# A change to a kernel

A Trainium2 kernel in raw Bass. Each change is traced through the code before it is run; then its result is given, and at the end why.

## The inputs

From the reference program:

~~~python
D_MODEL = 1024
BATCH = 1
SEQ = 256
DEPTH = 2
CTX_LEN = 256
GRID_W = 64
HEAD_DIM = 64
ROPE_THETA = 10000.0
Q_BLOCK = 128
A_HEADS = 8
A_KV_HEADS = 2
W_HEADS = 8
W_KV_HEADS = 2
WINDOW = 128
SSM_HEADS = 16
SSM_HEAD_DIM = 64
SSM_INNER = SSM_HEADS * SSM_HEAD_DIM
SSM_GROUPS = 2
SSM_STATE = 128
SSM_CONV = 3
SSM_CONV_CH = SSM_INNER + 2 * SSM_GROUPS * SSM_STATE
SSM_CHUNK = 128
N_BRANCH = 3
IN_SPLITS = (A_HEADS * HEAD_DIM, A_KV_HEADS * HEAD_DIM, A_KV_HEADS * HEAD_DIM,
             W_HEADS * HEAD_DIM, W_KV_HEADS * HEAD_DIM, W_KV_HEADS * HEAD_DIM,
             SSM_INNER, SSM_CONV_CH, 2 * SSM_HEADS, N_BRANCH * D_MODEL)
IN_PROJ_WIDTH = sum(IN_SPLITS)
N_EXPERTS = 64
TOP_K = 8
N_EXPERT_GROUPS = 8
TOPK_GROUPS = 4
D_EXPERT = 256
D_SHARED = 256
ROUTED_SCALE = 2.5
MOE_BLOCK = 128
EPS = 1e-6
kernel_name = 'hybrid_gqa_ssd_swa_moe_dit'
~~~

The reference program's inputs, by name, type and shape:

~~~text
x: float32 [1, 256, 1024]
c: float32 [1, 1024]
ctx: float32 [1, 256, 1024]
c_ctx: float32 [1024]
w_ada: float32 [2, 1024, 6144]
b_ada: float32 [2, 6144]
g_mix_pre: float32 [2, 1024]
g_mix_post: float32 [2, 1024]
g_ffn_pre: float32 [2, 1024]
g_ffn_post: float32 [2, 1024]
w_in: float32 [2, 1024, 7200]
g_q_a: float32 [2, 64]
g_k_a: float32 [2, 64]
sink_w: float32 [2, 8]
ssm_conv_w: float32 [2, 3, 1536]
ssm_conv_b: float32 [2, 1536]
ssm_dt_bias: float32 [2, 2, 16]
ssm_a_log: float32 [2, 2, 16]
ssm_d: float32 [2, 16]
ssm_norm: float32 [2, 1024]
w_br_a: float32 [2, 512, 1024]
w_br_w: float32 [2, 512, 1024]
w_br_s: float32 [2, 1024, 1024]
w_out: float32 [2, 1024, 1024]
w_router: float32 [2, 1024, 64]
b_router: float32 [2, 64]
we_gate: float32 [2, 64, 1024, 256]
we_up: float32 [2, 64, 1024, 256]
we_down: float32 [2, 64, 256, 1024]
ws_gate: float32 [2, 1024, 256]
ws_up: float32 [2, 1024, 256]
ws_down: float32 [2, 256, 1024]
~~~

## The kernel

This version passes the check below. Parts that the changes do not touch are left out, as marked.

~~~python
import numpy as np
from contextlib import ExitStack
import concourse.bass as bass
from concourse import mybir
F32 = mybir.dt.float32
ALU = mybir.AluOpType
ACT = mybir.ActivationFunctionType
AX = mybir.AxisListType
P = 128
D = 1024
KD = D // P
DEPTH = 2
LAT_TILES, CTX_TILES = 2, 2
TILES = LAT_TILES + CTX_TILES
TOK = TILES * P
SEG = LAT_TILES * P
HD = 64
HEADS, KV = 8, 2
# ... lines 19 to 22 left out
N_EXP, D_EXP = 64, 256
EPS = 1e-6
NEG = -1.0e30
SCALE = HD ** -0.5
ROUTED_SCALE = 2.5
TOP_K = 8
# ... lines 29 to 32 left out
HALF = P // 2
STATIC = 4
SINGLES = ((0, 34), (4, 8))
# ... lines 36 to 43 left out
XSTEPS = 11
X0 = 3
# ... lines 46 to 56 stand in the diff
C_ID, C_UT, C_LT, C_NA, C_NB, C_COS, C_SIN, C_TRI8, C_IOTA, C_TOKV, C_KROW, C_KCOL, C_THR, C_EID, C_COL, C_ONE, C_MOD, C_QUARTER, C_END = (
# ... lines 58 to 83 stand in the diff
    a, b = SINGLES[l]
    if l == 0:
# ... lines 86 to 88 left out
    return sum(slot in slots and b == 0 for _, slots, b in moe_steps(l)) + (slot == 2)
def constants():
# ... lines 91 to 117 left out
    half = HD // 2
# ... lines 119 to 128 left out
def ring_jobs():
    jobs, ends = [], [0]
# ... lines 131 to 147 left out
def build(nc, a, cst_d, out):
    jobs, ring_ends = ring_jobs()
    job_at = {j: i for i, j in enumerate(jobs)}
    out_tiles = [TILES, LAT_TILES]
    before = BEFORE
    ctx = ExitStack()
    with ctx:
        top = [nc.sbuf_base + 31 & ~31]
        def at(name, shape, offset, dt=F32):
            return nc.alloc_sbuf_tensor_at(name, shape, dt, offset=offset)
        def region(nbytes):
            o = top[0]
            top[0] += nbytes + 31 & ~31
            return o
        sems = {}
        def instance(name):
# ... lines 164 to 171 left out
            if stem[:-1].endswith("norm"):
                both = before[stem[:-1]]
                return stem[:-1], (both if l == "_1" else 0) + (both // 2 if stem[-1] == "1" else 0)
            return stem, before[stem] if l == "_1" else 0
        def sem(name):
            name = instance(name)[0]
            if name not in sems:
                sems[name] = ctx.enter_context(nc.semaphore(name))
            return sems[name]
        def stage(name, value):
            return sem(name), value + instance(name)[1]
        x = at("x", [P, TILES, D], region(TILES * D * 4))
        r_ring = region(RING * KD * NCH * 4)
        ring = at("ring", [P, RING, KD, NCH], r_ring)
        r_qT = region(10 * TOK * 4)
        bcc = at("bcc", [P, 4, TOK], region(4 * TOK * 4))
# ... lines 188 to 195 stand in the diff
        mT = at("mT", [P, KD, TOK], r_bc)
        cst = at("cst", [P, C_END], region(C_END * 4))
        r_qk = region(TILES * 1536 * 4)
# ... lines 199 to 208 left out
        xp = [at(f"xp{i}", [P, 2, SEG + 2], r_qT + i * XPB) for i in range(2)]
        cacc = at("cacc", [P, 2, TOK], r_qT + 2 * XPB)
        cu = at("cu", [P, 2, TOK], r_qT + 2 * XPB + 2 * TOK * 4)
        r_mod = r_qT + KD * TOK * 4
# ... lines 213 to 218 stand in the diff
        r_xs = region(TILES * SI * 4)
        xs = at("xs", [P, TILES, SI], r_xs)
        ysT = at("ysT", [P, KD, TOK], r_bc)
# ... lines 222 to 240 left out
        hgT = at("hgT", [P, 2, 2, P], r_t + 2 * D_EXP * 4)
# ... lines 242 to 269 left out
        dsk = at("dsk", [P, SH], region(64))
        brt = at("brt", [P, N_EXP], region(256))
        crow = at("crow", [4 * CONV_T + KD, P], region(512))
        ccol = at("ccol", [P, 4 * CONV_T + KD], region((4 * CONV_T + KD) * 4))
# ... lines 274 to 283 stand in the diff
        tsbq = at("tsbq", [N_EXP, QUARTERS, QUARTERS, P // QUARTERS], r_mvf)
# ... lines 285 to 289 left out
        place = at("place", [P, 2], region(32))
        stat = at("stat", [P, 8, 64], region(8 * 64 * 4))
        cT = at("cT", [P, 16], region(64))
        r_crw = region(512)
# ... lines 294 to 299 stand in the diff
        he_d = nc.dram_tensor("h_extra", (TOK, ROW - D), F32, kind="Internal").ap()
        modp_d = nc.dram_tensor("modulation_products", (2 * DEPTH, QUADS, 3, 2, D), F32, kind="Internal").ap()
        mod_d = nc.dram_tensor("modulation", (2 * DEPTH, 6 * D), F32, kind="Internal").ap()
        y_d = nc.dram_tensor("routed_rows", (TOK * TOP_K, D), F32, kind="Internal").ap()
        ident = cst[:, C_ID:C_ID + P]
# ... lines 305 to 311 left out
        wgu = [sem(f"gate_up_loaded{i}_0") for i in range(EXP_SLOTS)]
        wdn = [sem(f"down_loaded{i}_0") for i in range(EXP_SLOTS)]
# ... lines 314 to 316 left out
            return comb[b], stage(f"comb{b}_{l}", 16 * (u // ROW_SLOTS[l] + 1))
# ... lines 318 to 330 stand in the diff
            return mcol[:, s * KD + k:s * KD + k + 1]
        def normed_rows(t):
            return (hn if t < 2 else hn_late)[:, t % 2, :]
        def list_column(l, i):
            ranks, _, b = moe_steps(l)[i]
            alone, pairs, late = list_places(l)
# ... lines 337 to 345 left out
        def quarter_column(i):
            ranks, _, b = moe_steps(0)[i]
# ... lines 348 to 401 left out
        def ring_source(j):
            l, kind, n = jobs[j]
            rows = lambda w, c: w[:, c:c + NCH].rearrange("(k p) n -> p k n", p=P)
            if kind in ("ada0", "ada1"):
                return rows(a["w_ada"][l], (3 * D if kind == "ada1" else 0) + n * NCH)
            if kind in ("xbc", "qkv", "z", "gate"):
                base = {"xbc": COL_XBC, "qkv": COL_QKV, "z": COL_Z, "gate": COL_GATE}[kind]
                return rows(a["w_in"][l], base + n * NCH)
            if kind == "br" and n < 4:
                w = a[("w_br_a", "w_br_w")[n // 2]][l][:, (n % 2) * NCH:(n % 2 + 1) * NCH]
                return [(slice(g * HD, (g + 1) * HD), w[g * GQ * HD:(g + 1) * GQ * HD, :].rearrange("(h d) n -> d h n", d=HD)) for g in range(KV)]
# ... lines 413 to 418 stand in the diff
            j = job_at[(l, kind, n)]
# ... lines 420 to 427 left out
            def mark(self, ins, s=None):
                s = s if s is not None else self.own
                self.n[s.name] = self.n.get(s.name, 0) + 1
                ins.then_inc(s, 1)
            def run(self, ins, s=None):
                s = s if s is not None else self.own
                self.mark(ins, s)
                self.eng.wait_ge(s, self.n[s.name])
        block = ctx.enter_context(nc.Block())
        @block.sync
        def _(sp):
            def load_ring(j):
                if j >= RING:
                    sp.wait_ge(*last_use(j - RING))
                src = ring_source(j)
# ... lines 443 to 449 stand in the diff
            def load_down(slot, wd):
                load_weight(slot, 2, wd, D, wdn[slot])
            def expert(l, e):
                return [a[n][l, bass.ds(e, 1)].rearrange("o r n -> (o r) n") for n in ("we_gate", "we_up", "we_down")]
            sp.dma_start(cst[:, :], cst_d[:, 0:C_END]).then_inc(cond, 16)
            sp.dma_start(crw[0:8, :], a["c"].rearrange("o (k p) -> (o k) p", p=P)).then_inc(cond, 16)
            sp.dma_start(crw[8:16, :], a["c_ctx"].rearrange("(k p) -> k p", p=P)).then_inc(cond, 16)
            sp.dma_start(x[:, 0:LAT_TILES, :], a["x"][0].rearrange("(t p) d -> p t d", p=P)).then_inc(sem("x_loaded"), 16)
# ... lines 458 to 465 stand in the diff
                sp.wait_ge(sem("mod_written"), 16 * sets_before(l + 1))
                load_gate_up(2, a["ws_gate"][l], a["ws_up"][l])
                load_down(2, a["ws_down"][l])
                for j in range(ring_ends[l + 1] - RING, ring_ends[l + 1]):
                    sp.wait_ge(*last_use(j))
                steps = moe_steps(l)
                user = {}
                for i, (ranks, slots, block_) in enumerate(steps):
# ... lines 474 to 476 left out
                    if i == (STATIC, STATIC // 2)[l]:
                        sp.wait_ge(*stage(f"order_ready_{l}", 1))
                    ids = [r if r < STATIC else sp.value_load(xl[0:1, ORDER + r:ORDER + r + 1], min_val=0, max_val=N_EXP - 1) for r in ranks]
                    ws = [expert(l, e) for e in ids]
# ... lines 481 to 487 stand in the diff
                        if s in user:
# ... lines 489 to 496 stand in the diff
                n = sp.value_load(xl[0:1, X_COUNT:X_COUNT + 1], min_val=0, max_val=MAX_EXTRA[l])
                if l + 1 < DEPTH:
                    sp.wait_ge(*stage(f"mm_down_{l}", max(user[0], user[1]) + 1))
                    for j in range(ring_ends[l + 1], ring_ends[l + 1] + RING):
                        load_ring(j)
                sp.wait_ge(*stage(f"mm_down_{l}", len(steps)))
                with sp.Fori(0, extra_groups(l)) as o:
                    with sp.If(o * XG < n):
                        with sp.Fori(0, XG) as k:
                            j = o * XG + k
                            with sp.If(j < n):
                                e = sp.value_load(xl[0:1, bass.ds(j + X_EXPERT, 1)], min_val=0, max_val=N_EXP - 1)
                                sp.wait_ge(sem(f"x_step_{l}"), j * XSTEPS + (X0 - XSTEPS + 9))
                                for i, w in enumerate(expert(l, e)):
                                    load_weight(2, i, w, D if i == 2 else D_EXP, sem(f"x_weights_{l}"))
                                sp.wait_ge(sem(f"x_step_{l}"), j * XSTEPS + (X0 + 9))
                                sp.sem_inc(sem("sync_passed"), 1)
            sp.wait_ge(phase, 2 * len(PHASES))
            sp.dma_start(out[0].rearrange("(t p) d -> p t d", p=P), x[:, 0:LAT_TILES, :]).then_inc(sem("out_written"), 16)
            sp.wait_ge(sem("out_written"), 16)
        @block.gpsimd
        def _(pool):
            def rows(dst, src):
                pool.dma_start(dst, src).then_inc(param, 16)
            def dispatch(l):
                nt = out_tiles[l]
                def write_rows(t):
                    pool.wait_ge(*stage(f"hn_norm1_{l}", t + 1))
                    pool.dma_start((h_d if l else hq_d)[t * P:(t + 1) * P, 0:D], normed_rows(t)).then_inc(sem(f"h_written{t % 2}_{l}"), 16)
# ... lines 526 to 531 stand in the diff
                for i in range(XG_SLOTS):
                    nc.gpsimd.memset(xg[i][:, :], 0.0).then_inc(sem(f"rows_zeroed_{l}"), 1)
# ... lines 534 to 538 left out
                steps = moe_steps(l)
# ... lines 540 to 565 left out
                    gather(i)
                for i in range(len(steps)):
# ... lines 568 to 575 stand in the diff
                pool.wait_ge(*stage(f"list_ready_{l}", 1))
# ... lines 577 to 606 left out
            def mod_params(m):
                l, half = m // 2, m % 2
                if m:
                    pool.wait_ge(sem("mod_written"), 16 * m)
                pool.wait_ge(sem("mod_cleared"), m + 1)
                for s in range(2):
                    for v_ in range(3):
                        r = v_ * 16 + s * 8
                        pool.dma_start(mbias[r:r + 8, :], a["b_ada"][l, (half * 3 + v_) * D:(half * 3 + v_ + 1) * D].rearrange("(r p) -> r p", p=P))\
                            .then_inc(sem("mod_params"), 16)
                    for i, n in enumerate((("g_mix_pre", "g_mix_post"), ("g_ffn_pre", "g_ffn_post"))[half]):
                        r = 16 * (i + 1) + s * 8
                        pool.dma_start(mgain[r:r + 8, :], a[n][l].rearrange("(r p) -> r p", p=P)).then_inc(sem("mod_params"), 16)
            def mod_sums(m, chunks, rows):
                for n in chunks:
# ... lines 622 to 634 stand in the diff
                lo, hi = (0, 4 * D) if part == 0 else (4 * D, 6 * D)
                dst = bc1 if part == 0 else bc[:, 2:3]
                pool.dma_start(dst.rearrange("p v s n -> p (v s n)"), mod_d[m, lo:hi].partition_broadcast(P))\
                    .then_inc(sem(("mod_loaded", "gate_loaded")[part]), 16)
            def layer_params(l):
# ... lines 640 to 645 left out
                rows(brt[:, :], a["b_router"][l].partition_broadcast(P))
                rows(wdt[:, :, :], a["w_in"][l][:, COL_DT:COL_DT + 32].rearrange("(k p) n -> p k n", p=P))
            def norm_weight(l):
                rows(crow[48:56, :], a["ssm_norm"][l].rearrange("(k p) -> k p", p=P))
# ... lines 650 to 656 stand in the diff
                    mod_load(2 * l, 1)
                pool.wait_ge(phase, phase_start(l, "inproj"))
                for h in range(HEADS + KV):
# ... lines 660 to 666 stand in the diff
                pool.wait_ge(phase, phase_start(l, "attn"))
# ... lines 668 to 680 left out
        def _(pe):
            def mms(o, pairs, start=True, stop=True):
                for i, (lt, rh) in enumerate(pairs):
                    last = nc.tensor.matmul(o, lt, rh, start=start and i == 0, stop=stop and i == len(pairs) - 1)
                return last
# ... lines 686 to 690 left out
            nc.tensor.transpose(ps[:, 0, 0:16], crw[:, :], cst[0:16, C_ID:C_ID + 16]).then_inc(sem("mm_cond"), 1)
            pe.wait_ge(sem("cond_silu"), 2)
            pe.wait_ge(sem("banks_cleared"), 1)
            for l in range(DEPTH):
                nt = out_tiles[l]
                def mod_chunk(m, n):
                    w, ready = chunk(m // 2, f"ada{m % 2}", n)
                    pe.wait_ge(*ready)
                    bank = 7 - n % 2 if m == 0 else 7
                    done = 6 * m + n - (1 if m == 0 else 0)
                    if done > 0:
                        pe.wait_ge(sem("ev_mod"), done)
                    for k in range(KD):
                        j = k % QUADS
                        last = nc.tensor.matmul(ps[j * QCOLS:j * QCOLS + 2, bank, :], cT[:, k::8], w[:, k, :], start=k < QUADS, stop=k >= KD - QUADS)
                    last.then_inc(sem("mm_ada"), 1)
                def param_columns(l):
# ... lines 708 to 716 stand in the diff
                    for b in range(2):
                        u = 2 * t + b
                        if u >= 2:
                            pe.wait_ge(*stage(f"ev_{kind}_{l}", u - 1))
# ... lines 721 to 731 stand in the diff
                    if ct >= 2:
# ... lines 733 to 771 left out
                        pe.wait_ge(sem("ev_mod"), 6)
# ... lines 773 to 797 left out
                def scores(u):
# ... lines 799 to 803 left out
                    for g in range(KV):
                        part = slice(g * HD, (g + 1) * HD)
# ... lines 806 to 882 left out
                def outputs(u):
                    t, g = u // SG, u % SG
                    pe.wait_ge(*stage(f"masked_{l}", u + 1))
                    for p in range(4):
                        for i in range(2):
                            for h in (2 * p, 2 * p + 1):
                                c = (g * 8 + h) * HD
                                rows_, w = ((xs[:, t, c:c + HD], pup), (xdb[:, u % 2, h * HD:(h + 1) * HD], pex))[i]
# ... lines 891 to 918 left out
                for bn in range(6):
                    b, n = bn // 2, bn % 2
# ... lines 921 to 927 stand in the diff
                    pe.wait_ge(*g_ready)
# ... lines 929 to 931 left out
                    for t in range(nt):
                        if u >= 2:
                            pe.wait_ge(*stage(f"gated_{l}", u - 1))
                        mms(ps[:, u % 2, :], [(hT[:, k, t * P:(t + 1) * P], wg[:, k, :]) for k in range(KD)]).then_inc(sem(f"mm_gate_{l}"), 1)
# ... lines 936 to 1030 left out
                steps = moe_steps(l)
# ... lines 1032 to 1037 left out
                def gate_up(par, slots, bank=2, ks=range(KD)):
                    w = P // len(slots)
                    for k in ks:
# ... lines 1041 to 1047 stand in the diff
                    for n in range(2):
# ... lines 1049 to 1055 stand in the diff
                    for k in blocks:
                        m = nc.tensor.transpose(ps[:, k // 4, k % 4 * P:(k % 4 + 1) * P], xg[i % XG_SLOTS][:, k:D:KD], ident)
# ... lines 1058 to 1066 left out
                def do_gu(i):
# ... lines 1068 to 1073 left out
                    gate_up(i % 2, steps[i][1]).then_inc(sem(f"mm_gu_{l}"), 1)
# ... lines 1075 to 1154 left out
                for t in range(nt):
                    if t:
                        pe.wait_ge(*stage(f"combined_{l}", 3 * t))
                    for j in range(2):
                        rows_, landed = row_piece(l, t, 2 * j)
# ... lines 1160 to 1171 left out
        def _(act):
# ... lines 1173 to 1177 left out
            nc_a.activation(cT[:, :], cT[:, :], ACT.Copy).then_inc(sem("cond_silu"), 1)
            act.sem_inc(sem("cond_silu"), 1)
            for l in range(DEPTH):
                nt = out_tiles[l]
                def end():
                    act.wait_ge(do.own, do.n.get(do.own.name, 0))
# ... lines 1184 to 1192 stand in the diff
                def norm_squares(half, t, l=l):
                    if half:
                        act.wait_ge(*stage(f"xup_out_{l}", t + 1))
                    elif l:
                        act.wait_ge(*stage(f"xup_post_{l - 1}", t + 1))
                    do.run(nc_a.activation((junk_out if half else junk_in)[:, :], x[:, t, :], ACT.Square, accum_out=stat[:, 0, 16 + t:17 + t]), sem(f"sq_norm{half}_{l}"))
                def norm_root(half, t, l=l):
                    act.wait_ge(*stage(f"inv_norm{half}_{l}", t + 1))
                    do.run(nc_a.activation(stat[:, 2, 16 + t:17 + t], stat[:, 1, 16 + t:17 + t], ACT.Sqrt), sem(f"rstd_norm{half}_{l}"))
                def norm_turned(half, t, l=l):
                    for b in range(2):
                        u = 2 * t + b
                        act.wait_ge(*stage(f"mm_norm{half}_{l}", u + 1))
                        if half == 0 and l:
                            s = 0 if t < LAT_TILES else 1
                            for i in range(4):
                                k = 4 * b + i
                                ins = nc_a.activation(hT[:, k, t * P:(t + 1) * P], ps[:, u % 2, i * P:(i + 1) * P], ACT.Identity,
                                                      scale=scale_column(s, k), bias=shift_column(s, k))
                                do.mark(ins, sem(f"ev_norm0_{l}") if i == 3 else None)
                            continue
                        do.run(nc_a.activation(hT[:, 4 * b:4 * b + 4, t * P:(t + 1) * P],
                                               ps[:, (2 if half else 0) + u % 2, :].rearrange("p (k n) -> p k n", n=P), ACT.Copy), sem(f"ev_norm{half}_{l}"))
# ... lines 1216 to 1218 left out
                def post_tile(name, t, src, junk_):
                    if name == "post":
                        act.wait_ge(*stage(f"combined_{l}", 3 * (t + 1)))
                    do.run(nc_a.activation(junk_[:, :], src[:, t, :], ACT.Square, accum_out=stat[:, 0, t:t + 1]), sem(f"sq_{name}_{l}"))
                    act.wait_ge(*stage(f"inv_{name}_{l}", t + 1))
                    do.run(nc_a.activation(stat[:, 2, t:t + 1], stat[:, 1, t:t + 1], ACT.Sqrt), sem(f"rstd_{name}_{l}"))
                if l == 0:
# ... lines 1226 to 1241 stand in the diff
                for ct in range(CONV_T + 1):
                    if l == 0 and ct in (8, CONV_T):
                        mod_evac(0, 4 if ct == 8 else 5)
# ... lines 1245 to 1258 left out
                def evac_qT(t):
                    nonlocal e
                    for ty in range(2):
                        for part in range(2):
                            if part == 0 and not has_q(l, t):
                                continue
                            if l == 0 and e == 0:
                                act.wait_ge(sem("mod_written"), 16)
# ... lines 1267 to 1295 left out
                for i in range(len(units) + 1):
                    if i < len(units):
# ... lines 1298 to 1303 left out
                        for g in range(KV):
                            do.mark(nc_a.activation(pr[:, 2 * (i % 2) + g, 0:n], ps[:, 2 * (i % 2) + g, 0:n], ACT.Exp, bias=stat[:, 3, col + g:col + g + 1],
                                                    scale=SCALE, accum_out=stat[:, 4, col + g:col + g + 1]), sem(f"prob_{l}"))
# ... lines 1307 to 1340 left out
                for u in range(nt * SG):
# ... lines 1342 to 1344 left out
                    two = ps[:, 1 + 2 * (u % 2):3 + 2 * (u % 2), :].rearrange("p a (h n) -> p (a h) n", n=P)
# ... lines 1346 to 1418 left out
                steps = moe_steps(l)
# ... lines 1420 to 1457 left out
                act.wait_ge(*stage(f"ev_ya_{l}", len(steps)))
# ... lines 1459 to 1475 left out
        def _(dve):
            do = Steps(dve, sem("dve_order"))
# ... lines 1478 to 1480 left out
            for l in range(DEPTH):
# ... lines 1482 to 1489 stand in the diff
                    do.run(v.tensor_tensor(mparts[r, 0, :], mparts[r, 0, :], mgain[r, :], ALU.mult), sem("mod_done"))
                def clear_gains():
                    do.run(v.memset(mgain[:, :], 1.0), sem("mod_cleared"))
# ... lines 1493 to 1501 left out
                def norm_inverse(half, t, l=l):
                    dve.wait_ge(*stage(f"sq_norm{half}_{l}", t + 1))
                    inverse_of(16 + t, D, sem(f"inv_norm{half}_{l}"))
                def norm_rows(half, t, l=l):
                    s, row = 0 if t < LAT_TILES else 1, normed_rows(t)
                    dve.wait_ge(*stage(f"rstd_norm{half}_{l}", t + 1))
                    if half == 0:
                        do.run(v.tensor_scalar(row, x[:, t, :], stat[:, 2, 16 + t:17 + t], None, ALU.mult), sem(f"hn_norm0_{l}"))
                        return
                    dve.wait_ge(sem("mod_loaded"), 16 * (l + 1))
# ... lines 1512 to 1520 stand in the diff
                    inverse_of(t, D, sem(f"inv_{name}_{l}"))
                    dve.wait_ge(*stage(f"rstd_{name}_{l}", t + 1))
                    dve.wait_ge(sem("gate_loaded"), 16 * (2 * l + 1 + (name == "post")))
                    do.run(v.scalar_tensor_tensor(tmp[:, :], src[:, t, :], stat[:, 2, t:t + 1], bc[:, 2, s, :], ALU.mult, ALU.mult))
                    do.run(v.tensor_tensor(x[:, t, :], x[:, t, :], tmp[:, :], ALU.add), sem(f"xup_{name}_{l}"))
                if l == 0:
                    clear_gains()
                    dve.wait_ge(cond, 48)
# ... lines 1529 to 1542 stand in the diff
                dve.wait_ge(phase, phase_start(l, "inproj"))
                for i in range(2):
# ... lines 1545 to 1549 left out
                for ct in range(CONV_T):
# ... lines 1551 to 1558 left out
                    do.run(v.scalar_tensor_tensor(o, src[:, :, 2:SEG + 2], wcol(2), o, ALU.mult, ALU.add), sem(f"conv_{l}"))
# ... lines 1560 to 1585 left out
                def rope(t, ty):
# ... lines 1587 to 1612 left out
                        do.mark(v.tensor_tensor(qd, qs, q4(rt[:, 0:512]), ALU.add) if t < LAT_TILES else v.tensor_copy(qd, qs))
# ... lines 1614 to 1620 stand in the diff
                    w = (10 - h0) * HD
                    src = qk[:, t, h0 * HD:640]
# ... lines 1623 to 1628 left out
                    do.run(v.reciprocal(stat[:, 1, tile], stat[:, 0, tile]), sem(f"inv_qk_{l}"))
# ... lines 1630 to 1641 left out
                for i in range(len(units) + 2):
                    if i < len(units):
# ... lines 1644 to 1646 left out
                        two = lambda r: stat[:, r, col:col + KV]
# ... lines 1648 to 1718 left out
                            dve.wait_ge(sem("mod_written"), 16 * (2 * l + 2))
# ... lines 1720 to 1849 left out
                def list_round(r, s=None):
                    top, rows = tsb[:, HALF + r * TOP_K:HALF + (r + 1) * TOP_K], vrank[:, 0:nt * P]
# ... lines 1852 to 1868 left out
                alone, pairs, late = list_places(l)
# ... lines 1870 to 1873 left out
                for first, stop, col in pairs:
                    cols = slice(col, col + (stop - first) // 2)
# ... lines 1876 to 1889 left out
                steps = moe_steps(l)
# ... lines 1891 to 1901 left out
                def stage_rows(i):
# ... lines 1903 to 1905 left out
                    for j, r in enumerate(ranks):
                        rows = slice(j * h, (j + 1) * h)
# ... lines 1908 to 1921 left out
                for i in range(len(steps)):
# ... lines 1923 to 1946 left out
                    if i == LIST_STEP[l] + 1:
                        dve.wait_ge(*stage(f"mm_all_lists_{l}", 1))
                        cols = slice(0, nt * N_EXP)
# ... lines 1950 to 1983 left out
                def add_rows(t, j):
                    rows_, landed = row_piece(l, t, 2 * j + 1)
# ... lines 1986 to 2119 left out
          'w_router', 'b_router', 'we_gate', 'we_up', 'we_down', 'ws_gate', 'ws_up', 'ws_down']
# ... lines 2121 to 2127 stand in the diff
        arrays[f"in_{name}"] = v
# ... lines 2129 to 2135 left out
~~~

## The check

Each version is built for the chip and then run in the instruction-level simulator with its race detector on. The run must end, and the outputs must be finite and agree with the reference within bounds. A version can fail by a data race, a semaphore race, a deadlock, NaN or inf, wrong values, a read of memory that it has not written, or a refusal by the build. The simulator fills memory that was never written with NaN and refuses most reads of bytes that still belong to an earlier tile.

## Change 1, to the kernel above

~~~diff
--- before.py
+++ after.py
@@ -46,11 +46,10 @@
 NCH = 512
 COL_XBC, COL_DT, COL_QKV, COL_Z, COL_GATE = 2560, 4096, 0, 1536, 4128
 RING = 3
-EXP_SLOTS = 5
-SLOT_ORDER = (0, 1, 3, 2, 4)
-DMA_SCRATCH = 4096
+EXP_SLOTS = 4
 QUADS, QCOLS = 4, 32
 QUARTERS = 4
+FIRST_ON_ACT = ((6, 1), (7, 0), (7, 1))
 GATHERED = (16 * (QUARTERS + 1), 16)
 X_GATHERED = (32, 16)
 LOOP_SEMS = ("x_step", "x_gath", "x_scat", "x_weights", "x_staged")
@@ -58,26 +57,23 @@
     0, 128, 256, 384, 512, 640, 768, 896, 960, 1025, 1029, 1093, 1094, 1102, 1103, 1107, 1108, 1109, 1110)
 def moe_steps(l):
     one = lambda r, s: ((r,), (s,), 0)
+    two = lambda r, s: ((r, r + 1), (s, s + 1), 0)
     if l == 0:
         steps = [one(r, s) for r, s in enumerate((0, 1, 3, 2))]
         singles = [r for r in range(STATIC, SINGLES[0][1]) if r != TWICE[0]]
         singles.insert(22, TWICE[0])
-        n = STATIC
         for i in range(15):
-            for r in singles[2 * i:2 * i + 2]:
-                s = SLOT_ORDER[n % EXP_SLOTS]
+            for s in range(2):
+                r = singles[2 * i + s]
                 steps += [one(r, s)] + ([((r,), (s,), 1)] if r == TWICE[0] else [])
-                n += 1
-            r = SINGLES[0][1] + 2 * i
-            steps.append(((r, r + 1), tuple(SLOT_ORDER[(n + j) % EXP_SLOTS] for j in range(2)), 0))
-            n += 2
+            steps.append(two(34 + 2 * i, 2))
         return steps
     order = [(8 + 2 * i, 9 + 2 * i) for i in range(28)]
     for r in range(*SINGLES[1]):
         order.insert(18 + 3 * (r - SINGLES[1][0]), (r,))
-    steps, at_slot = [((0, 1), (0, 1), 0), ((2, 3), (3, 2), 0)], STATIC
+    steps, at_slot = [((0, 1), (0, 1), 0), ((2, 3), (3, 2), 0)], 0
     for ranks in order:
-        steps.append((ranks, tuple(SLOT_ORDER[(at_slot + j) % EXP_SLOTS] for j in range(len(ranks))), 0))
+        steps.append((ranks, tuple((at_slot + j) % EXP_SLOTS for j in range(len(ranks))), 0))
         at_slot += len(ranks)
     return steps
 def list_places(l):
@@ -188,8 +184,8 @@
         r_btok = region(TILES * 2 * SN * 4)
         btok = at("btok", [P, TILES, 2 * SN], r_btok)
         hT = at("hT", [P, KD, TOK], region(KD * TOK * 4))
-        esl = at("esl", [P, EXP_SLOTS - 1, 3, 2048], r_ring)
-        assert top[0] - r_ring >= (EXP_SLOTS - 1) * 3 * 2048 * 4
+        esl = at("esl", [P, EXP_SLOTS, 3, 2048], r_ring)
+        assert top[0] - r_ring >= EXP_SLOTS * 3 * 2048 * 4
         r_bc = region(6 * D * 4)
         bc = at("bc", [P, 3, 2, D], r_bc)
         zs = at("zs", [P, TILES, D], r_bc)
@@ -213,6 +209,7 @@
         mstg = at("mstg", [P, NCH], r_mod)
         mparts = at("mparts", [48, QUADS, P], r_mod + 2048)
         mrow = mparts[:, 0, :]
+        mstg_odd = at("mstg_odd", [P, NCH], r_mod + 2048)
         r_bias = region(2 * P * 4)
         mbias = at("mbias", [48, P], r_bias)
         mgain = at("mgain", [48, P], r_bias + P * 4)
@@ -274,10 +271,7 @@
         r_wdt = region(KD * 32 * 4)
         wdt = at("wdt", [P, KD, 32], r_wdt)
         strict = at("strict", [P, 2, P], r_wdt)
-        r_five = region(3 * 4096)
         r_small = region(9 * P * 4)
-        assert r_small == r_five + 3 * 4096
-        fifth = [at("fifth_gate_up", [P, 2, 2048], r_five), at("fifth_down", [P, 2048], r_bc + 4 * D * 4)]
         dts = at("dts", [P, 9, 2, TILES, SH], r_small)
         yts = at("yts", [P, 4, P], r_small + 2 * P * 4)
         wr = at("wr", [P, KD, N_EXP], r_mvf)
@@ -294,6 +288,8 @@
         crw = at("crw", [16, P], r_crw)
         mcol = at("mcol", [P, 48], r_crw)
         cbm = at("cbm", [P, 2, P], region(2 * P * 4))
+        of_cond = place[:, 0:2]
+        bias_col, gain_col = stat[:, 3, 0:32], stat[:, 4, 0:32]
         ps = ctx.enter_context(nc.psum_tensor("ps", [P, 8, NCH], F32))
         h_d = nc.dram_tensor("h_rows", (LAT_TILES * P, ROW), F32, kind="Internal").ap()
         hq_d = nc.dram_tensor("h_quarters", (TOK, D), F32, kind="Internal").ap()
@@ -318,13 +314,6 @@
         def piece_summed(l, u):
             t, i = u // 4, u % 4
             return stage(f"combined_{l}", 3 * t + i // 2 + 1) if i % 2 else stage(f"mm_sum_{l}", 2 * t + i // 2 + 1)
-        def slot_part(s, i):
-            if s < EXP_SLOTS - 1:
-                return esl[:, s, i, :]
-            return fifth[1][:, :] if i == 2 else fifth[0][:, i, :]
-        def slot_gate_up(s):
-            both = esl[:, s, 0:2, :] if s < EXP_SLOTS - 1 else fifth[0][:, :, :]
-            return both.rearrange("p a (k n) -> p k a n", n=D_EXP)
         def scale_column(s, k):
             return mcol[:, 16 + s * KD + k:17 + s * KD + k]
         def shift_column(s, k):
@@ -413,6 +402,8 @@
             if kind == "br":
                 return rows(a["w_br_s"][l], (n % 2) * NCH)
             return rows(a["w_out"][l], n * NCH)
+        def stored_before(m, n):
+            return 6 * m + n - 4
         def parts(j):
             return KV if jobs[j][1] == "br" and jobs[j][2] < 4 else 1
         def chunk(l, kind, n):
@@ -443,7 +434,7 @@
                 for part, w in src if parts(j) > 1 else [(slice(0, P), src)]:
                     sp.dma_start(ring[part, j % RING, 0:w.shape[1], :], w).then_inc(full[j % RING], 16)
             def load_weight(slot, i, w, n, s):
-                sp.dma_start(slot_part(slot, i).rearrange("p (k n) -> p k n", n=n), w.rearrange("(p k) n -> p k n", p=P)).then_inc(s, 16)
+                sp.dma_start(esl[:, slot, i, :].rearrange("p (k n) -> p k n", n=n), w.rearrange("(p k) n -> p k n", p=P)).then_inc(s, 16)
             def load_gate_up(slot, wg, wu):
                 load_weight(slot, 0, wg, D_EXP, wgu[slot])
                 load_weight(slot, 1, wu, D_EXP, wgu[slot])
@@ -458,8 +449,6 @@
             sp.dma_start(x[:, LAT_TILES:, :], a["ctx"][0].rearrange("(t p) d -> p t d", p=P)).then_inc(sem("x_loaded"), 16)
             for l in range(DEPTH):
                 for j in range(ring_ends[l] + (RING if l else 0), ring_ends[l + 1]):
-                    if jobs[j] == (0, "xbc", 1):
-                        sp.wait_ge(sem("mod_done"), 1)
                     load_ring(j)
                 nt = out_tiles[l]
                 sp.wait_ge(*stage(f"mm_br_{l}", 6 * nt))
@@ -481,7 +470,7 @@
                     for w, s in zip(ws, slots):
                         if s in user:
                             sp.wait_ge(*stage(f"mm_gu_{l}", user[s] + 1))
-                        elif 2 <= s < EXP_SLOTS - 1:
+                        elif s >= 2:
                             sp.wait_ge(*stage(f"mm_sgu_{l}", nt))
                         load_gate_up(s, w[0], w[1])
                     for w, s in zip(ws, slots):
@@ -489,8 +478,6 @@
                             sp.wait_ge(*stage(f"mm_down_{l}", user[s] + 1))
                         elif s == 2:
                             sp.wait_ge(*stage(f"mm_sdown_{l}", nt))
-                        elif s == EXP_SLOTS - 1:
-                            sp.wait_ge(*stage(f"xup_out_{l}", nt))
                         load_down(s, w[2])
                         user[s] = i
                 sp.wait_ge(*stage(f"list_ready_{l}", 1))
@@ -526,6 +513,8 @@
                 for t in range(nt - 1):
                     write_rows(t)
                 write_rows(nt - 1)
+                pool.wait_ge(*stage(f"xup_out_{l}", nt))
+                mod_load(2 * l + 1, 1)
                 for i in range(2):
                     pool.wait_ge(*stage(f"h_written{i}_{l}", 16 * nt // 2))
                 pool.wait_ge(*stage(f"mm_wT_{l}", 1))
@@ -568,8 +557,6 @@
                     if i + XG_SLOTS < len(steps):
                         gather(i + XG_SLOTS)
                     scatter(i)
-                pool.wait_ge(*stage(f"mm_down_{l}", len(steps)))
-                mod_load(2 * l + 1, 1)
                 if l + 1 < DEPTH:
                     layer_params(l + 1)
                     norm_weight(l + 1)
@@ -622,13 +609,13 @@
                     pool.wait_ge(sem("ev_mod"), 6 * m + n + 1)
                     for s in range(2):
                         pool.dma_start(modp_d[m, :, n // 2, s, n % 2 * NCH:(n % 2 + 1) * NCH], mstg[s::QCOLS, :]).then_inc(sem("products_stored"), 16)
-                pool.wait_ge(sem("products_stored"), 192 * m + 32 * (chunks[-1] + 1))
+                pool.wait_ge(sem("products_stored"), 32 * stored_before(m, chunks[-1] + 1))
                 pool.dma_start(mparts[rows, :, :], modp_d[m].rearrange("j v s (k p) -> (v s k) j p", p=P)[rows]).then_inc(sem("mod_params"), 16)
             def mod_store(m):
-                if m:
-                    mod_sums(m, range(6), slice(0, 48))
-                pool.wait_ge(sem("mod_done"), m + 2)
-                pool.dma_start(mod_d[m].rearrange("(r p) -> r p", p=P), mrow).then_inc(sem("mod_written"), 16)
+                rows_ = slice(0 if m else 32, 48)
+                mod_sums(m, range(0 if m else 4, 6), rows_)
+                pool.wait_ge(sem("mod_done"), m + 1)
+                pool.dma_start(mod_d[m].rearrange("(r p) -> r p", p=P)[rows_], mrow[rows_]).then_inc(sem("mod_written"), 16)
             def mod_load(m, part):
                 if part == 0:
                     pool.wait_ge(sem("mod_written"), 16 * sets_with(m))
@@ -650,7 +637,6 @@
             layer_params(0)
             norm_weight(0)
             mod_params(0)
-            mod_sums(0, range(4), slice(0, 32))
             for l in range(DEPTH):
                 if l:
                     pool.wait_ge(*stage(f"xup_post_{l - 1}", out_tiles[l - 1]))
@@ -660,7 +646,6 @@
                     pool.dma_start(gqk[:, h * HD:(h + 1) * HD],
                                    a["g_q_a" if h < HEADS else "g_k_a"][l].partition_broadcast(P)).then_inc(sem("gqk_loaded"), 16)
                 if l == 0:
-                    mod_sums(0, range(4, 6), slice(32, 48))
                     mod_store(0)
                     pool.wait_ge(sem("mod_written"), 16)
                     mod_load(0, 1)
@@ -708,9 +693,20 @@
                     pe.wait_ge(param, params_at(l, 0))
                     nc.tensor.transpose(ps[:, 4, 0:56], crow[:, :], cst[0:56, C_ID:C_ID + 56]).then_inc(sem(f"mm_ccol_{l}"), 1)
                 def modulation_columns(m):
-                    r = 48 if m else 32
-                    pe.wait_ge(sem("mod_done"), m + 2 if m else 1)
-                    nc.tensor.transpose(ps[:, 7 if m else 5, 64:64 + r], mparts[0:r, 0, :], cst[0:r, C_ID:C_ID + r]).then_inc(sem("mm_mcol"), 1)
+                    pe.wait_ge(sem("mod_done"), m + 1)
+                    nc.tensor.transpose(ps[:, 7, 64:112], mparts[0:48, 0, :], cst[0:48, C_ID:C_ID + 48]).then_inc(sem("mm_mcol"), 1)
+                def first_params():
+                    pe.wait_ge(sem("mod_params"), 16 * 10)
+                    nc.tensor.transpose(ps[:, 2, 0:32], mbias[0:32, :], cst[0:32, C_ID:C_ID + 32])
+                    nc.tensor.transpose(ps[:, 2, 32:64], mgain[0:32, :], cst[0:32, C_ID:C_ID + 32]).then_inc(sem("mm_mcol"), 1)
+                def first_columns(n):
+                    pe.wait_ge(sem("ev_mod"), n + 1)
+                    if n == 0:
+                        pe.wait_ge(sem("of_cond_ready"), 1)
+                    for k in range(4):
+                        c = n // 2 * 16 + n % 2 * 4 + k
+                        m = mms(ps[:, 3 if n % 2 else 5, c:c + 9:8], [((mstg_odd if n % 2 else mstg)[:, k * P:(k + 1) * P], of_cond)])
+                    m.then_inc(sem("mm_mcol"), 1)
                 def norm_tile(half, t, l=l):
                     kind = f"norm{half}"
                     pe.wait_ge(*stage(f"hn_{kind}_{l}", t + 1))
@@ -721,11 +717,20 @@
                         cols = [slice(4 * b + i, D, KD) if half else slice((4 * b + i) * P, (4 * b + i + 1) * P) for i in range(4)]
                         transposes(2 + u % 2 if half else u % 2, [normed_rows(t)[:, c] for c in cols]).then_inc(sem(f"mm_{kind}_{l}"), 1)
                 if l == 0:
-                    for n in range(4):
-                        mod_chunk(0, n)
-                        norm_tile(0, n)
+                    mod_chunk(0, 0)
+                    norm_tile(0, 0)
+                    norm_tile(0, 1)
+                    first_params()
+                    mod_chunk(0, 1)
+                    first_columns(0)
+                    norm_tile(0, 2)
+                    norm_tile(0, 3)
+                    mod_chunk(0, 2)
+                    first_columns(1)
+                    mod_chunk(0, 3)
+                    first_columns(2)
                     param_columns(0)
-                    modulation_columns(0)
+                    first_columns(3)
                 pe.wait_ge(phase, phase_start(l, "inproj"))
                 def conv_transposes(ct):
                     pe.wait_ge(*stage(f"conv_u_{l}", ct + 1))
@@ -921,7 +926,7 @@
                     if bn == 4:
                         if l + 1 < DEPTH:
                             modulation_columns(2 * l + 2)
-                            pe.wait_ge(sem("mcol_ready"), l + 2)
+                            pe.wait_ge(sem("mcol_ready"), l + 3)
                         row_transposes("gn", nt, y)
                     wg, g_ready = chunk(l, "gate", bn)
                     wb, b_ready = chunk(l, "br", bn)
@@ -1041,7 +1046,7 @@
                         for j, s in enumerate(slots):
                             rows = slice(j * w, (j + 1) * w)
                             m = nc.tensor.matmul(ps[rows, bank, :].rearrange("p (a n) -> p a n", a=2), xgT[:, par, k, rows],
-                                                 slot_gate_up(s)[:, k], start=k == 0, stop=k == KD - 1)
+                                                 esl[:, s, 0:2, :].rearrange("p a (k n) -> p k a n", n=D_EXP)[:, k], start=k == 0, stop=k == KD - 1)
                     return m
                 def down(par, slots):
                     w = P // len(slots)
@@ -1049,7 +1054,7 @@
                         for c in range(2):
                             for j, s in enumerate(slots):
                                 rows = slice(j * w, (j + 1) * w)
-                                m = nc.tensor.matmul(ps[rows, 4 + n, :], hgT[:, par, c, rows], slot_part(s, 2)[:, c * D + n * NCH:c * D + (n + 1) * NCH],
+                                m = nc.tensor.matmul(ps[rows, 4 + n, :], hgT[:, par, c, rows], esl[:, s, 2, c * D + n * NCH:c * D + (n + 1) * NCH],
                                                      start=c == 0, stop=c == 1)
                     return m
                 def x_blocks(i, blocks):
@@ -1184,9 +1189,12 @@
                     act.sem_inc(phase, 1)
                 def mod_evac(m, n):
                     act.wait_ge(sem("mm_ada"), 6 * m + n + 1)
-                    if 6 * m + n:
-                        act.wait_ge(sem("products_stored"), 32 * (6 * m + n))
-                    do.run(nc_a.activation(mstg[:, :], ps[:, 7 - n % 2 if m == 0 else 7, :], ACT.Copy), sem("ev_mod"))
+                    if stored_before(m, n) > 0:
+                        act.wait_ge(sem("products_stored"), 32 * stored_before(m, n))
+                    elif n >= 2:
+                        act.wait_ge(sem("mm_mcol"), n if n < 4 else 5)
+                    stage_ = mstg_odd if m == 0 and n in (1, 3) else mstg
+                    do.run(nc_a.activation(stage_[:, :], ps[:, 7 - n % 2 if m == 0 else 7, :], ACT.Copy), sem("ev_mod"))
                 def rstd(src, n, waits, ready):
                     act.wait_ge(*waits)
                     do.run(nc_a.activation(stat[:, 2, 0:n], stat[:, 1, 0:n], ACT.Sqrt), ready)
@@ -1226,16 +1234,20 @@
                     for t in range(TILES):
                         norm_squares(0, t)
                         norm_root(0, t)
-                    for n in range(4):
-                        mod_evac(0, n)
-                        norm_turned(0, n)
+                    mod_evac(0, 0)
+                    norm_turned(0, 0)
+                    norm_turned(0, 1)
+                    mod_evac(0, 1)
+                    norm_turned(0, 2)
+                    norm_turned(0, 3)
+                    mod_evac(0, 2)
+                    mod_evac(0, 3)
                     act.sem_inc(phase, 1)
                     param_columns(0)
-                    act.wait_ge(sem("mcol_ready"), 1)
-                    for k in range(4, KD):
-                        for s in range(2):
-                            part = hT[:, k, s * SEG:(s + 1) * SEG]
-                            do.mark(nc_a.activation(part, part, ACT.Identity, scale=scale_column(s, k), bias=shift_column(s, k)))
+                    act.wait_ge(sem("mcol_ready"), 2)
+                    for k, s in FIRST_ON_ACT:
+                        part = hT[:, k, s * SEG:(s + 1) * SEG]
+                        do.mark(nc_a.activation(part, part, ACT.Identity, scale=scale_column(s, k), bias=shift_column(s, k)))
                     end()
                 act.wait_ge(phase, phase_start(l, "inproj"))
                 act.wait_ge(*stage(f"xp_zero_{l}", 2))
@@ -1482,8 +1494,9 @@
                 nt = out_tiles[l]
                 def end():
                     dve.sem_inc(phase, 1)
-                def modulation(m, r=slice(0, 48)):
-                    dve.wait_ge(sem("mod_params"), 16 * (11 * (m + 1) + (m > 0 or r.start > 0)))
+                def modulation(m):
+                    r = slice(0 if m else 32, 48)
+                    dve.wait_ge(sem("mod_params"), 16 * 11 * (m + 1))
                     do.run(v.tensor_tensor(mparts[r, 0:2, :], mparts[r, 0:2, :], mparts[r, 2:4, :], ALU.add))
                     do.run(v.tensor_tensor(mparts[r, 0, :], mparts[r, 0, :], mparts[r, 1, :], ALU.add))
                     do.run(v.scalar_tensor_tensor(mparts[r, 0, :], mparts[r, 0, :], cst[r, C_MOD:C_MOD + 1], mbias[r, :], ALU.add, ALU.add))
@@ -1512,9 +1525,17 @@
                     do.run(v.scalar_tensor_tensor(row, x[:, t, :], stat[:, 2, 16 + t:17 + t], bc1[:, 1, s, :], ALU.mult, ALU.mult))
                     do.run(v.tensor_tensor(row, row, bc1[:, 0, s, :], ALU.add), sem(f"hn_norm1_{l}"))
                 def modulation_columns(m):
-                    dve.wait_ge(sem("mm_mcol"), m // 2 + 1)
-                    r = 48 if m else 32
-                    do.run(v.tensor_copy(mcol[:, 0:r], ps[:, 7 if m else 5, 64:64 + r]), sem("mcol_ready"))
+                    dve.wait_ge(sem("mm_mcol"), m // 2 + 5)
+                    do.run(v.tensor_copy(mcol[:, :], ps[:, 7, 64:112]), sem("mcol_ready"))
+                def first_columns(half):
+                    cols = lambda z: z.rearrange("p (v s k) -> p v s k", v=2, k=KD)[:, :, :, 4 * half:4 * half + 4]
+                    dve.wait_ge(sem("mm_mcol"), 4 + half)
+                    do.run(v.tensor_tensor(cols(mcol[:, 0:32]), cols(ps[:, 3 if half else 5, 0:32]), cols(bias_col), ALU.add))
+                    do.run(v.tensor_tensor(cols(mcol[:, 0:32]), cols(mcol[:, 0:32]), cols(gain_col), ALU.mult), sem("mcol_ready"))
+                def modulate_first(pairs):
+                    for k, s in pairs:
+                        part = hT[:, k, s * SEG:(s + 1) * SEG]
+                        do.mark(v.tensor_scalar(part, part, scale_column(s, k), shift_column(s, k), ALU.mult, ALU.add))
                 def post_rows(name, t, src):
                     s = 0 if t < LAT_TILES else 1
                     dve.wait_ge(*stage(f"sq_{name}_{l}", t + 1))
@@ -1529,14 +1550,16 @@
                     for t in range(TILES):
                         norm_inverse(0, t)
                         norm_rows(0, t)
-                    modulation(0, slice(0, 32))
+                    do.run(v.tensor_reduce(of_cond, ident.rearrange("p (j c) -> p c j", c=QCOLS)[:, 0:2], AX.X, ALU.add), sem("of_cond_ready"))
+                    dve.wait_ge(sem("mm_mcol"), 1)
+                    do.run(v.tensor_copy(stat[:, 3:5, 0:32], ps[:, 2, 0:64].rearrange("p (a n) -> p a n", a=2)))
+                    do.run(v.tensor_scalar(bias_col[:, 16:32], bias_col[:, 16:32], 1.0, None, ALU.add))
                     end()
-                    modulation_columns(0)
                     dve.wait_ge(*stage("ev_norm0_0", 2 * TILES))
-                    for k in range(4):
-                        for s in range(2):
-                            part = hT[:, k, s * SEG:(s + 1) * SEG]
-                            do.mark(v.tensor_scalar(part, part, scale_column(s, k), shift_column(s, k), ALU.mult, ALU.add))
+                    first_columns(0)
+                    modulate_first([(k, s) for k in range(4) for s in range(2)])
+                    first_columns(1)
+                    modulate_first([(k, s) for k in range(4, KD) for s in range(2) if (k, s) not in FIRST_ON_ACT])
                     dve.wait_ge(do.own, do.n[do.own.name])
                     sinks(0)
                     end()
@@ -1614,7 +1637,7 @@
                     ks, kd = cur[:, nh * HD - P:nh * HD], rq[:, u % 2, 512:640]
                     do.run(v.tensor_tensor(kd, ks, rt[:, 512:640], ALU.add) if t < LAT_TILES else v.tensor_copy(kd, ks), sem(f"roped_{l}"))
                 if l == 0:
-                    modulation(0, slice(32, 48))
+                    modulation(0)
                 for t in range(TILES):
                     dve.wait_ge(*stage(f"ev_proj_{l}", qkv_until(l, t)))
                     h0 = 0 if has_q(l, t) else HEADS
@@ -2121,7 +2144,7 @@
 def kernel(**inputs):
     import concourse.bacc as bacc
     from concourse.bass_utils import run_bass_kernel_spmd
-    nc = bacc.Bacc("TRN2", target_bir_lowering=False, num_devices=1, dynamic_dma_scratch_size=DMA_SCRATCH)
+    nc = bacc.Bacc("TRN2", target_bir_lowering=False, num_devices=1)
     arrays, aps = {}, {}
     for name in _NAMES:
         v = np.ascontiguousarray(inputs[name])
~~~

### Trace

1. Hunks in order:
   - Constants: `EXP_SLOTS` 5→4, `SLOT_ORDER` and `DMA_SCRATCH` dropped, `FIRST_ON_ACT` added.
   - `moe_steps`: slots are chosen modulo 4.
   - `esl` and its assert: still four slots.
   - `mstg_odd` added at `r_mod + 2048`; `r_five`/`fifth` removed.
   - `of_cond` on `place`, `bias_col`/`gain_col` on `stat`; slot helpers removed; `stored_before` added.
   - SP: direct `esl` destinations; the `mod_done` ring wait and the fifth slot's `xup_out` wait removed.
   - Pool: `mod_load(2l+1,1)` moved up, store counts changed, first sums dropped.
   - PE: `first_params`/`first_columns`, banks 2, 3, 5; `mod_done`, `mcol_ready` counts.
   - ACT: `mod_evac` waits, interleaving, and the first modulation.
   - DVE: `modulation`, column building, modulation split.
   - Builder: default DMA scratch.

2. Space. `esl` takes 4·3·2048·4 = 98304 bytes. From `r_ring`: ring 49152, qT 20480, bcc 8192, btok 4096 (SN=128), hT 16384, sum 98304, so the assert holds exactly. `r_five` frees 12288 bytes. If the default scratch is the 16 KiB carveout that the Trainium skill's SBUF page gives, scratch grows by 16384−4096 = 12288. The net change is zero. `of_cond` and the columns sit in existing regions.

3. Can slots collide? In layer 0, singles use 0 and 1 and pairs use (2,3). In layer 1 the pairs run (0,1),(2,3); `order[18]` is a single at `at_slot`=36, slot 0; then (1,2),(3,0), single 1, and so on. No pair repeats a slot. In the steps loop every reload of a slot in `user` waits `mm_gu` or `mm_down` at `user[s] + 1`. Slots 0 and 1 are exactly the ring bytes; first use follows `last_use`. Slots 2 and 3 wait `mm_sgu` nt, which covers hT, as slot 3 did before. The next layer's ring waits `max(user[0], user[1]) + 1`. Ranks are emitted in the old order, so list columns keep their places. How the TWICE step updates `user` is in lines left out.

4. First chunks, PE order: chunk 0, tiles 0 and 1, params, chunk 1, columns 0, tiles 2 and 3, chunk 2, columns 1, chunk 3, columns 2, `param_columns`, columns 3. ACT order: evac 0, turned 0 and 1, evac 1, turned 2 and 3, evac 2, evac 3. Is there a cycle? `mm_mcol` reaches 1 at params and n+2 after columns n. Evac 2 waits `mm_ada` 3 and `mm_mcol` 2 (columns 0, earlier on PE). Evac 3 waits `mm_ada` 4 and `mm_mcol` 3 (columns 1, before chunk 3). Columns 1 wait `ev_mod` 2, given after turned 1, whose transposes PE issued before chunk 1. Columns 0 wait `of_cond_ready`, set after four DVE norm rows that need only ACT's opening squares and roots. DVE's wait for `mm_mcol` 1 comes after that. No cycle appears.

5. Staging bytes. n=0 and 2 use `mstg`, n=1 and 3 use `mstg_odd`. Overwriting `mstg` at n=2 needs columns 0 complete; overwriting odd at n=3 needs columns 1 complete; both are waited. `mstg_odd` overlaps all 2048 bytes of `mparts`. Its last reader is columns 3, `mm_mcol`=5. Evac 4 waits `n if n < 4 else 5`, and Pool's sums DMA waits `ev_mod` 5 and 6, so the DMA is ordered behind. Whether lines 199 to 208 place another early buffer there is not printed.

6. PSUM. `mod_chunk(0,2)` waits `ev_mod` 1 before bank 7, and chunk 3 waits 2 before bank 6. Columns 0 and 2 write bank 5, columns 1 and 3 bank 3, params bank 2, `param_columns` bank 4, norm tiles banks 0 and 1. DVE reads bank 2 after `mm_mcol` 1, bank 5 after 4, bank 3 after 5; no later writer in a bank precedes the in-projection phase, which needs DVE's second `end()`. Each start clears bits, not data, by the Trainium skill's PSUM page, and every column matmul is a complete group, so earlier columns survive.

7. Arithmetic. `of_cond[p,c]` is 1 where p%32 equals c, giving the sum over four quads. Output column c = (n//2)·16 + (n%2)·4 + k, with c+8 for the second condition; this is v·16+s·8+k, the layout that `scale_column` reads. mcol = (sum + bias [+1 for rows 16:32]) · gain, with gain 1.0 in rows 0:16 from `clear_gains`. Evac copies all 128 partitions and a zero weight would keep a NaN; PE first waits `banks_cleared`, whose body is left out, though its name and the old full-height copies of banks 6 and 7 fit zeroed banks.

8. Params: `mod_params` 160 = 6 bias + 4 gain DMAs. The eleventh is issued only after `ev_mod` 6, so no other increment can meet that wait. The `modulation(0)` wait of 176 and 352 for m=1 match 11 per set. The transposes' shapes are [32,128] to [128,32], legal. The DVE sum takes only one PSUM tensor input.

9. Store counts: m=0 stores n=4 and 5 only. Evac 5 waits 32·1, evac (1,0) waits 32·2, sums wait 64 for m=0 and 256 for m=1 (2+6 stores of 32). `mod_done` goes to 1 per set, so m+1 agrees in store and PE. `mod_d[0]` gets rows 32:48 only; `mod_load(0,1)` reads from 4D = row 32. `mod_loaded` is waited at 16·(l+1) for norm 1, whose set is 2l+1, so set 0's unwritten front has no printed reader.

10. Column counts: `mcol_ready` 1 and 2 from the first columns, 3 from m=2; PE waits l+3 = 3 at l=0. `mm_mcol` becomes 6 for m=2 and DVE waits 2//2+5 = 6. Layer 1 ACT columns come after `mm_norm0_1`, behind that PE wait. `mcol` lies on `crw`, read by the first PE transpose, before any `mm_mcol`.

11. First modulation: ACT takes (6,1),(7,0),(7,1) after `mcol_ready` 2; DVE takes the rest after `ev_norm0_0` 8. The pieces are disjoint and both engines drain before the phase increment. `stat` rows 3 and 4 are apart from ACT's row 2.

12. Moved `mod_load(2l+1,1)`: its target is bytes 16384 to 24576 of `r_bc`, the exact range `fifth_down` used behind the same `xup_out` guard. The last reader is `post_rows("out")`, ended by xup_out. `mod_d` is already complete, since hn_norm1 needs the front part Pool loaded after `mod_written`. `gate_loaded` is in flight one at a time. The Pool wait cannot block, as hn_norm1 for the last tile has passed.

13. The removed ring wait on `mod_done` guarded no bytes: ring slots keep `last_use(j - RING)`, and the ring does not overlap `mparts`.

14. No fault was found. The riskiest new access is `mstg_odd` over `mparts`, closed by `act.wait_ge(sem("mm_mcol"), n if n < 4 else 5)` together with Pool's `ev_mod` wait. Residual risk lies in the unprinted layout and in the bank clearing. The forecast is that the check is passed.

Verdict before the run: it passes the check (chance of passing: 83 in 100).

### Result

The version passed the check. It also gave the right result on a Trainium2 chip.

## Why change 1 passed

A near version failed with a data race:

~~~text
PsumBankConflict: PSUM bank conflict (core 0): DVE READ(ps) and the earlier PE WRITE(ps) both use PSUM bank 5, partitions 0-31, and nothing orders them: the earlier instruction is PE instruction #38 and engine DVE is only synchronized with PE instructions through #27.
Prior Instruction I-4807 :  PE Matmult out=[dt.float32@ps_set+2562:[[4096, 128], [8, 2]]] in=[dt.float32@place_151_set:[[2, 128], [1, 2]], dt.float32@mstg_72_set+256:[[512, 128], [1, 128]]] start_tensor_calc=True stop_tensor_calc=True tile_size=(128, 128) tile_position=(0, 0) 
[cut]
~~~

From that version to this one:

~~~diff
--- before.py
+++ after.py
@@ -698,6 +698,6 @@
                 def first_params():
                     pe.wait_ge(sem("mod_params"), 16 * 10)
-                    nc.tensor.transpose(ps[:, 5, 64:96], mbias[0:32, :], cst[0:32, C_ID:C_ID + 32])
-                    nc.tensor.transpose(ps[:, 5, 96:128], mgain[0:32, :], cst[0:32, C_ID:C_ID + 32]).then_inc(sem("mm_mcol"), 1)
+                    nc.tensor.transpose(ps[:, 2, 0:32], mbias[0:32, :], cst[0:32, C_ID:C_ID + 32])
+                    nc.tensor.transpose(ps[:, 2, 32:64], mgain[0:32, :], cst[0:32, C_ID:C_ID + 32]).then_inc(sem("mm_mcol"), 1)
                 def first_columns(n):
                     pe.wait_ge(sem("ev_mod"), n + 1)
@@ -706,5 +706,5 @@
                     for k in range(4):
                         c = n // 2 * 16 + n % 2 * 4 + k
-                        m = mms(ps[:, 5, c:c + 9:8], [((mstg_odd if n % 2 else mstg)[:, k * P:(k + 1) * P], of_cond)])
+                        m = mms(ps[:, 3 if n % 2 else 5, c:c + 9:8], [((mstg_odd if n % 2 else mstg)[:, k * P:(k + 1) * P], of_cond)])
                     m.then_inc(sem("mm_mcol"), 1)
                 def norm_tile(half, t, l=l):
@@ -1531,5 +1531,5 @@
                     cols = lambda z: z.rearrange("p (v s k) -> p v s k", v=2, k=KD)[:, :, :, 4 * half:4 * half + 4]
                     dve.wait_ge(sem("mm_mcol"), 4 + half)
-                    do.run(v.tensor_tensor(cols(mcol[:, 0:32]), cols(ps[:, 5, 0:32]), cols(bias_col), ALU.add))
+                    do.run(v.tensor_tensor(cols(mcol[:, 0:32]), cols(ps[:, 3 if half else 5, 0:32]), cols(bias_col), ALU.add))
                     do.run(v.tensor_tensor(cols(mcol[:, 0:32]), cols(mcol[:, 0:32]), cols(gain_col), ALU.mult), sem("mcol_ready"))
                 def modulate_first(pairs):
@@ -1553,5 +1553,5 @@
                     do.run(v.tensor_reduce(of_cond, ident.rearrange("p (j c) -> p c j", c=QCOLS)[:, 0:2], AX.X, ALU.add), sem("of_cond_ready"))
                     dve.wait_ge(sem("mm_mcol"), 1)
-                    do.run(v.tensor_copy(stat[:, 3:5, 0:32], ps[:, 5, 64:128].rearrange("p (a n) -> p a n", a=2)))
+                    do.run(v.tensor_copy(stat[:, 3:5, 0:32], ps[:, 2, 0:64].rearrange("p (a n) -> p a n", a=2)))
                     do.run(v.tensor_scalar(bias_col[:, 16:32], bias_col[:, 16:32], 1.0, None, ALU.add))
                     end()
~~~

The tight place is PSUM bank use while DVE and PE overlap. After `first_params()` PE goes on to `first_columns(0)`, and nothing makes it wait for DVE's copy of the parameters. `first_columns` waits on `ev_mod` and, at n=0, on `of_cond_ready`, which DVE sets before that copy.

The near version put both in bank 5. The message's write is at `ps_set+2562` = 5·512+2 with `mstg_72_set+256`, so it is n=0, k=2. DVE was synchronized only through PE #27, so the reader is likely `tensor_copy` of `ps[:, 5, 64:128]`. Its columns are disjoint from column 2, but the rule in the message is per bank and partitions, and the Trainium skill's PSUM page gives the same rule by bank and quadrant.

Here `ps[:, 2, 0:32]` and `ps[:, 2, 32:64]` keep the parameters out of banks 5 and 3.

A second overlap had the same form (not run alone): DVE reads half 0 at `mm_mcol` 4 while PE may issue `first_columns(3)`. `3 if n % 2 else 5` puts half 0 (n=0, 2) in bank 5 and half 1 (n=1, 3) in bank 3. `dve.wait_ge(sem("mm_mcol"), 4 + half)` then covers the last writer of each bank.

The trace in hindsight. The forecast was right. Step 6 decided it: it lists bank 2 for parameters, 5 and 3 for columns, and finds no later writer in a bank that DVE reads. It does not say why disjoint columns of one bank would have failed, and step 14 ranks `mstg_odd` over `mparts` as riskiest, where the near version broke on the banks.

Step 3 is false in "singles use 0 and 1": the first four layer 0 singles use slots 0, 1, 3, 2; only the later ones use 0 and 1.

Left-out lines or a guess: step 2 on the default scratch size, step 5 on lines 199 to 208, step 6 on what the in-projection phase needs, step 7 on the bank clearing. The result settles the build, the layout and the clearing as doubts for this version.

To carry over. When small PE results are read by another engine while PE keeps issuing, list for each bank every PE write after the increment that the reader waits on. Disjoint columns of a bank do not separate them; a different bank or a wait does.
